# A change to a kernel

A Trainium2 kernel in raw Bass. Each change is traced through the code before it is run; then its result is given, and at the end why.

## The inputs

From the reference program:

~~~python
D_MODEL = 1024
BATCH = 1
SEQ = 512
DEPTH = 2
MLA_HEADS = 8
QK_NOPE_DIM = 64
QK_ROPE_DIM = 32
V_HEAD_DIM = 64
Q_LORA_RANK = 384
KV_LORA_RANK = 256
ROPE_THETA = 10000.0
Q_BLOCK = 128
MLA_WIDTH = MLA_HEADS * V_HEAD_DIM
POOL_WINDOWS = (2, 4, 8, 16)
POOL_GROUP_DIM = 64
POOL_WIDTH = len(POOL_WINDOWS) * POOL_GROUP_DIM
SG_HEADS = 4
SG_HEAD_DIM = 64
SG_WIDTH = SG_HEADS * SG_HEAD_DIM
SG_CHUNK = 128
D_MIX = MLA_WIDTH + POOL_WIDTH + SG_WIDTH
IN_COLS = Q_LORA_RANK + KV_LORA_RANK + QK_ROPE_DIM + POOL_WIDTH + 2 * SG_WIDTH
D_FF = -(-(8 * D_MODEL) // (3 * 256)) * 256
EPS = 1e-6
GRID_W = 64
CTX_LEN = 256
N_EVEN = (DEPTH + 1) // 2
N_ODD = DEPTH // 2
H_A = 4
DK_A = 128
DV_A = 128
H_B = 4
DK_B = 64
DV_B = 128
CONV_W = 3
CHUNK = 32
MIX_W = H_A * DV_A + H_B * DV_B
N_HEADS_C = 8
N_KV_C = 2
GROUP_C = N_HEADS_C // N_KV_C
HEAD_DIM = 128
AXIS_DIM = HEAD_DIM // 2
D_QKV_C = (N_HEADS_C + 2 * N_KV_C) * HEAD_DIM
D_FF_2 = ((8 * D_MODEL // 3 + 255) // 256) * 256
def setup_inputs(seed=0):
    out = dict(first_inputs(seed))
    for name, value in second_inputs(seed + 1).items():
        if name != "x":
            out[name + "_2"] = value
    return out
def setup_inputs(seed=0):
    import zlib
    import numpy as np
    out = dict(_drawn_inputs(seed))
    spreads = {}
    factors = {'q_norm': 8.0,
     'kv_norm': 6.834,
     'norm_g_2': 2.742,
     'hgrn_lb_2': 4.798,
     'ab_out_g_2': 8.0,
     'attn_qk_g_2': 8.0}
    for name, (base, spread) in spreads.items():
        noise = np.random.default_rng([zlib.crc32(name.encode()), seed]).standard_normal(out[name].shape)
        drawn = base * np.exp(spread * noise) if base else spread * noise
        out[name] = __import__('jax').numpy.asarray(drawn.astype(out[name].dtype))
    for name, factor in factors.items():
        out[name] = (out[name] * factor).astype(out[name].dtype)
    return out
~~~

## The kernel

This version passes the check below. Parts that the changes do not touch are left out, as marked.

~~~python
from contextlib import ExitStack, contextmanager
import numpy as np
import concourse.bass as bass
from concourse import mybir
F32 = mybir.dt.float32
F32R = mybir.dt.float32r
I32 = mybir.dt.int32
ALU = mybir.AluOpType
ACT = mybir.ActivationFunctionType
AX = mybir.AxisListType
P = 128
T = 512
# ... lines 13 to 23 left out
FT = F // P
# ... lines 25 to 31 left out
class Tally:
# ... lines 33 to 42 left out
    def at(self, engine, name, i=None):
        marks, bodies = self.known
        if not marks:
            return 1
        n, loop = marks[engine, name]
        if loop is None:
            return n
        body, times = bodies[engine, loop]
        return n + (times - 1 if i is None else i) * body
# ... lines 52 to 66 left out
    def turns(self, engine, handle, name, times, done=0):
        start = self.n.get(engine, 0)
        with handle.Fori(done, times) as i:
# ... lines 70 to 73 left out
        self.bodies[engine, name] = (body, times)
        self.n[engine] = start + body * times
def tables():
    cols = {}
    cols["ident"] = np.eye(P)
# ... lines 79 to 123 left out
    at, parts = {}, []
    for name, a in cols.items():
        a = np.ascontiguousarray(a, np.float32)
        at[name] = (sum(x.shape[1] for x in parts), a.shape[1])
        parts.append(a)
    return np.concatenate(parts, axis=1), at
def build(nc, a, out, scratch, known):
    tally = Tally(known)
    did, at, now = tally.did, tally.at, tally.now
    ctx = ExitStack()
    with ctx:
# ... lines 135 to 161 left out
        ident, ones = keep("ident", [P, P]), keep("ones", [P, P])
# ... lines 163 to 183 left out
        vtok, _ = lay(end, ("vtok", [P, 4, NH * VD], F32))
        pm, pt, send = lay(vend, ("pm", [P, 4, T], F32), ("pt", [P, 4, T], F32))
        prow, vstage = lay(vend, ("prow", [P, 2, T + 2 * PAD], F32))
        pw, pd, vr, _ = lay(vstage, ("pw", [P, 2, T + 2 * PAD], F32), ("pd", [P, 2, T], F32), ("vr", [P, 16], F32))
        vsq, _ = lay(vstage, ("vsq", [P, 4 * SGW], F32))
        qT, kend = lay(send, ("qT", [P, NH, T], F32))
        kT, end1 = lay(kend, ("kT", [P, NH, T], F32))
        posi, posf, posn, _ = lay(send, ("posi", [P, T], I32), ("posf", [P, T], F32), ("posn", [P, T], F32))
        smx, _ = lay(end1, ("smx", [P, 4, 4], F32))
        FH, FL, silu, _ = lay(stage, ("FH", [P, QUARTERS[0], T], F32R), ("FL", [P, QUARTERS[0], T], F32R), ("silu", [P, 2, T], F32))
        w_s, w_sT, b_s, w_p, sgrow, _ = lay(stage + 76 * 1024, ("w_s", [P, 4, P], F32), ("w_sT", [P, 4, P], F32), ("b_s", [1, 4 * P], F32),
                                            ("w_p", [P, 2, P], F32), ("sgrow", [P, SGW], F32))
# ... lines 196 to 200 left out
        place_r, _ = lay(lasting2 - size([P, P]) - size([P, 8, P]), ("place_r", [P, 8, P], F32R))
        silu1, _ = lay(arena, ("silu1", [P, 2, T], F32))
        FH1, FL1, ctxend = lay(lasting2, ("FH1", [P, QUARTERS[0], T], F32R), ("FL1", [P, QUARTERS[0], T], F32R))
        cH, cL, ctxT1, _ = lay(lasting2, ("cH", [P, KD, TC], F32R), ("cL", [P, KD, TC], F32R), ("ctxT1", [P, KD, TC], F32))
        ctxin2, _ = lay(lasting2, ("ctxin2", [P, 2, D], F32))
        ctxin, _ = lay(stage + 76 * 1024, ("ctxin", [P, 2, D], F32))
# ... lines 207 to 209 left out
        class Latent:
            def __init__(self):
# ... lines 212 to 243 left out
                self.y2, _ = lay(adaend, f("y2", KD, N))
        class Pass:
            def __init__(self, n, N, start):
# ... lines 247 to 250 left out
                self.y2, _ = lay(adaend, f("y2", KD, N))
                assert e <= adaend
        class ContextPass:
            def __init__(self):
# ... lines 255 to 258 left out
                self.qa, self.ga, self.gb, out, keys, self.qb, self.kb, values, e = lay(
                    ctxend, f("qa", HA, N), f("ga", HA, N), f("gb", HA, N), f("b0", HA, N), f("k0", HA, N), f("qb", 2, N), f("kb", 2, N),
# ... lines 261 to 263 left out
                self.b0, self.k0 = out, keys
# ... lines 265 to 269 left out
                self.b1, self.k1, states = lay(rows, f("b1", HA, N), f("k1", HA, N))
# ... lines 271 to 280 left out
                self.y2, _ = lay(PT_.last, f("y2", KD, N))
# ... lines 282 to 286 left out
        ctxT, _ = lay(PT_.part, ("ctxT", [P, KD, TC], F32))
# ... lines 288 to 290 left out
        j_y, _ = lay(j_end, ("j_y", [P, KD, T], F32))
        PM = Pass("m", T, lasting)
        xin, _ = lay(latents, ("xin", [P, 4, D], F32))
        xout, _ = lay(latents, ("xout", [P, 4, D], F32))
        G = [ctx.enter_context(nc.psum_tensor(f"G{i}", [P, 512], F32)) for i in range(4)]
        S = [ctx.enter_context(nc.psum_tensor(f"S{i}", [P, 512], F32)) for i in range(2)]
        M = [ctx.enter_context(nc.psum_tensor(f"M{i}", [P, 512], F32)) for i in range(2)]
        def sem(name):
            return ctx.enter_context(nc.semaphore(name))
        pe_done, act_done, dve_done = sem("pe_done"), sem("act_done"), sem("dve_done")
# ... lines 301 to 344 left out
        for name, places in (("b0", (some, most, most, range(4))), ("t", (range(8),) * 3)):
# ... lines 346 to 356 left out
        block = ctx.enter_context(nc.Block())
# ... lines 358 to 516 left out
        def _(pool):
            c0, n = a["at"]["ident"]
            pool.dma_start(ident[:, :], a["tables"][:, c0:c0 + n]).then_inc(early_loaded, 16)
# ... lines 520 to 539 left out
            cut = first["b0.gu3"]
            low_parts(0, cut)
            sides(1)
            cut1 = first["b1.o"] + 2
            low_parts(cut, cut1)
            pool.wait_ge(pe_done, at("pe", "b1.att.scores"))
            pool.dma_start(ctxin[:, :, :], a["ctx_2"][0].rearrange("(t p) d -> p t d", p=P)).then_inc(ctx_loaded, 16)
            pool.wait_ge(pe_done, at("pe", f"b1.pv{NH - 1}"))
# ... lines 548 to 554 left out
            pool.wait_ge(pe_done, at("pe", "b1.dn.last"))
# ... lines 556 to 563 left out
        EARLY = {"b1.n1": {1: (0, 1), 2: (2, 3), 3: (4, 5)}, "m.y2": {1: (0, 1), 2: (2, 3), 3: (4, 5)}, "t.y2": {2: (0, 1, 2, 3), 3: (4, 5)}}
        ADDED = {*(f"b{l}.n{i}" for l in range(DEPTH) for i in (1, 2)), "fin", "c.n1", "t.n1", "c.n2", "k.n1",
                 *(f"{n}.y{i}" for n in "ctm" for i in (1, 2))}
        @block.scalar
        def _(act):
# ... lines 569 to 727 left out
            def turned_context(half):
                for i in range(2):
                    act.wait_ge(pe_done, at("pe", f"ctx.{half}"))
                    dst = (ctxT1 if half < 2 else ctxT)[:, 4 * half % 8 + 2 * i:4 * half % 8 + 2 * i + 2, :]
                    nc.scalar.activation(dst.rearrange("p k t -> p (k t)"), S[i][:, :], ACT.Copy)\
                        .then_inc(act_done, did("act", f"ctx.{2 * half + i}"))
            def context_columns(x_fresh):
                ps, N, c = PC, TC, first["c.ab"]
                norm = lambda k0, k1: rounded("b1.n2", k1, hH, f"b1.o{KD - 1}", k0=k0)
# ... lines 737 to 739 left out
                def gate(d, j):
                    b, k = ((ps.b0, ps.k0), (ps.b1, ps.k1))[d]
# ... lines 742 to 747 left out
                for k in range(KD):
                    added_square("c.n1", k, ctxT1[:, k, :], lambda k: act.wait_ge(act_done, at("act", f"ctx.{k // 2}")))
# ... lines 750 to 755 left out
                for k in range(KD):
                    added_square("b1.n2", k, xT[:, k, :], x_fresh)
                stats_before[0] = "b1.n2.sum"
# ... lines 759 to 763 left out
                root("b1.n2", T // P, D)
# ... lines 765 to 796 left out
            def context_recurrence():
                ps, N = PC, TC
                ig, lf, mm_, bl, ra, rb, wi, wk, em = (t[0:64, :] for t in ps.rows)
                def decays(z):
                    h, d = divmod(z, 2)
                    m = f"c.A{h}{d}"
                    e1, e2, e3 = ht[:, 0, 0:N], ht[:, 1, 0:N], (ps.b0, ps.b1)[d][:, h, :]
# ... lines 804 to 809 left out
                for d, b in enumerate((ps.b0, ps.b1)):
# ... lines 811 to 867 left out
                for k in range(KD):
                    act.wait_ge(dve_done, at("dve", f"c.h{k}"))
                    if k == 0:
                        act.wait_ge(pe_done, at("pe", f"b1.up{FT - 1}"))
# ... lines 872 to 893 left out
            for l in range(DEPTH):
# ... lines 895 to 899 left out
                if l == 0:
                    hi(c + 2)
                    hi(c + 3)
                    for k in range(4):
                        added_square(f"{n}.n2", k, xT[:, k, :], x_fresh)
                    hi(c + 4)
                    stats(f"{n}.n2", KD, lambda k: xT[:, k, :], x_fresh, k0=4)
                    rounded(f"{n}.n2", KD, hH, f"{n}.o{KD - 1}", late=c + 5)
                    feed_forward(n, last=("b1.n1", lambda n, k: (xT[:, k, :], lambda k: act.wait_ge(dve_done, at("dve", f"{n}.down3.{k}")))))
# ... lines 909 to 911 left out
            def latent_columns():
# ... lines 913 to 921 left out
                for k in range(KD):
                    added_square("c.y1", k, PC.y[:, k, :], lambda k: act.wait_ge(act_done, at("act", f"c.y{k}")))
                stats_before[0] = "c.y1.sum"
                root("c.y1", TC // P, D)
                hi(c + 4)
                hi(c + 5)
                for k in range(KD):
                    added_square("c.n2", k, ctxT[:, k, :], lambda k: act.wait_ge(dve_done, at("dve", f"c.x1.{k}")))
                stats_before[0] = "c.n2.sum"
# ... lines 931 to 934 left out
                root("c.n2", TC // P, D)
                hi(c + 8)
                act.wait_ge(x_out, 16)
                rounded("c.n2", KD, PC.nH, None, TC, shift("c", 3))
# ... lines 939 to 1085 left out
            def projected(n, y, N, K, after=()):
                c = first[f"{n}.o"]
                for k in range(K):
                    act.wait_ge(pe_done, at("pe", f"{n}.o{k}"))
                    nc.scalar.activation(y[:, k, :], G[k % 4][:, 0:N], ACT.Copy).then_inc(act_done, did("act", f"{n}.y{k}"))
                    if n != "c":
                        added_square(f"{n}.y1", k, y[:, k, :], lambda k: act.wait_ge(act_done, at("act", f"{n}.y{k}")))
# ... lines 1093 to 1097 left out
            def ended(n, y, N, which):
                if which == 1:
                    stats(f"{n}.y1", KD, None, None, N, k0=KD)
                else:
                    stats(f"{n}.y2", KD, lambda k: y[:, k, :], lambda k: act.wait_ge(dve_done, at("dve", f"{n}.down3.{k}")), N, k0=6)
            def second_half(ps, x, between=iter(())):
                n, N = ps.n, ps.N
                stats(f"{n}.n2", KD, lambda k: x[:, k, :], lambda k: act.wait_ge(dve_done, at("dve", f"{n}.x1.{k}")), N)
                rounded(f"{n}.n2", KD, hH, f"{n}.o{KD - 1}", N, shift(n, 3), late=first[f"{n}.o"] + 5)
                feed_forward(n, ps.silu, N, between, (f"{n}.y2", lambda n, k: (ps.y2[:, k, :], lambda k: act.wait_ge(dve_done, at("dve", f"{n}.down3.{k}")))))
                ended(n, ps.y2, N, 2)
            for k in range(KD):
                added_square("fin", k, xT[:, k, :], lambda k: act.wait_ge(dve_done, at("dve", f"b1.down3.{k}")))
# ... lines 1111 to 1120 left out
            for k in range(KD):
                added_square("c.y2", k, PC.y2[:, k, :], lambda k: act.wait_ge(dve_done, at("dve", f"c.down3.{k}")))
            stats_before[0] = "c.y2.sum"
            projected("t", PT_.y, T, KD, ((2, lambda: root("c.y2", TC // P, D)),))
# ... lines 1125 to 1181 left out
        def _(dve):
# ... lines 1183 to 1479 left out
            def context_columns():
# ... lines 1481 to 1487 left out
                residuals("b1", 0, 2)
                added_sums("c.n1", N)
                residuals("b1", 2, 4)
                roots("c.n1", N)
                residuals("b1", 4, 6)
                dve.wait_ge(pe_done, at("pe", "c.n1.bc"))
                normed("c.n1", KD, lambda k: ctxT1[:, k, :], gain("c", 0), cH, cL, N, shift("c", 0))
                residuals("b1", 6, 8)
                added_sums("b1.n2")
                roots("b1.n2")
                tokens(ps.va, "ai", 0)
                tokens(ps.va, "ai", 1)
                dve.wait_ge(pe_done, at("pe", "b1.n2.bc"))
                for k, _ in enumerate(norming("b1.n2", KD, lambda k: xT[:, k, :], lambda k: g_ffn[:, 1, k:k + 1], hH, hL)):
# ... lines 1502 to 1521 left out
            def context_recurrence():
# ... lines 1523 to 1526 left out
                for d, (b, k) in enumerate(((ps.b0, ps.k0), (ps.b1, ps.k1))):
# ... lines 1528 to 1540 left out
                def decays(z):
                    h, d = divmod(z, 2)
                    m, b = f"A{h}{d}", (ps.b0, ps.b1)[d]
# ... lines 1544 to 1554 left out
                def decayed(z):
                    h, d = divmod(z, 2)
                    m, k, e3 = f"A{h}{d}", (ps.k0, ps.k1)[d][:, h, :], (ps.b0, ps.b1)[d][:, h, :]
# ... lines 1558 to 1571 left out
                def states_a(z):
                    h, d = divmod(z, 2)
                    m, e3, last = f"A{h}{d}", (ps.b0, ps.b1)[d][:, h, :], ends[d][1]
# ... lines 1575 to 1581 left out
                def out_a(z):
# ... lines 1583 to 1585 left out
                    if d == 0:
                        own(V.tensor_copy(ps.b0[:, h, :], M[0][:, 0:N]), f"{m}.o")
                    else:
                        own(V.tensor_tensor(ps.qa[:, h, :], ps.b0[:, h, :], M[0][:, 0:N], ALU.add), f"{m}.o")
# ... lines 1590 to 1733 left out
            for k in range(KD):
                residuals("b0", k, k + 1)
                if k:
                    added_sum("b0.n2", k - 1)
            added_sum("b0.n2", KD - 1)
            roots("b0.n2")
            dve.wait_ge(pe_done, at("pe", "b0.n2.bc"))
            normed("b0.n2", KD, lambda k: xT[:, k, :], lambda k: g_ffn[:, 0, k:k + 1], hH, hL)
            feed_forward("b0", xT, last="b1.n1")
# ... lines 1743 to 1746 left out
            feed_forward("b1", xT, T, FH1, FL1, silu1, False, context_recurrence())
# ... lines 1748 to 1754 left out
            def add_to(n, which, y, x, g, N):
                for k in range(KD):
# ... lines 1757 to 1759 left out
                    if n == "c" and which == 1:
                        dve.wait_ge(act_done, at("act", f"ctx.{4 + k // 2}"))
# ... lines 1762 to 1766 left out
            def second_half(ps, x, p, between=iter(())):
                n, N = ps.n, ps.N
                mean(f"{n}.n2", N)
                normed(f"{n}.n2", KD, lambda k: x[:, k, :], gain(p, 2), hH, hL, N, shift(p, 3))
                feed_forward(n, ps.y2, N, ps.FH, ps.FL, ps.silu, fresh=True, between=between, last=f"{n}.y2")
                added(n, 2, ps.y2, x, gain(p, 3), N)
            def own(ins, name):
                return ins.then_inc(dve_done, did("dve", f"t.{name}"))
            def latent_columns():
# ... lines 1776 to 1784 left out
                added_sums("c.y1", TC)
                tokens(ps.va, "ai", 0)
                roots("c.y1", TC)
                tokens(ps.va, "ai", 1)
                dve.wait_ge(pe_done, at("pe", "c.y1.bc"))
                add_to("c", 1, PC.y, ctxT, gain("c", 1), TC)
                added_sums("c.n2", TC)
                roots("c.n2", TC)
                dve.wait_ge(pe_done, at("pe", "c.n2.bc"))
                dve.wait_ge(x_out, 16)
                normed("c.n2", KD, lambda k: ctxT[:, k, :], gain("c", 2), PC.nH, PC.nL, TC, shift("c", 3))
# ... lines 1796 to 1814 left out
            def context_feed_forward(between):
                ps, total = PC, PC.y2
# ... lines 1817 to 2076 left out
            added("c", 2, PC.y2, ctxT, gain("c", 3), TC)
            added("t", 1, PT_.y, xT, gain("t", 1), T)
            second_half(PT_, xT, "t", key_values())
            columns("m", range(4))
            mean("m.n1")
            normed("m.n1", KD, lambda k: xT[:, k, :], gain("m", 0), hH, hL, T, shift("m", 0))
            dve.wait_ge(axial_loaded, 16 * 3)
            turned = lambda g: j_qc[:, g, :] if g < NH else j_kl[:, g - NH, :]
            def turn(i):
                for b, bank in enumerate((M[1], S[0])):
                    g = HEADS[2 * i + b]
                    dve.wait_ge(pe_done, at("pe", f"m.swap{g}"))
                    dve.wait_ge(dve_done, here())
                    t = turned(g)
                    V.tensor_tensor(ht[:, b, :], bank[:, :], sin2[:, :], ALU.mult).then_inc(dve_done, did("dve", f"m.rs{g}"))
                    V.tensor_tensor(t, t, cos2[:, :], ALU.mult).then_inc(dve_done, did("dve", f"m.rc{g}"))
                    dve.wait_ge(dve_done, here())
                    V.tensor_tensor(t, t, ht[:, b, :], ALU.add).then_inc(dve_done, did("dve", f"m.rot{g}"))
            for i in range(NH // 2 + 1):
                dve.wait_ge(act_done, at("act", f"m.p{i}.root"))
                dve.wait_ge(dve_done, here())
                V.reciprocal(ncol[:, 0:8], M[0][:, 0:8]).then_inc(dve_done, did("dve", f"m.p{i}.rec"))
                if i:
                    turn(i - 1)
                for b in range(2):
                    g = HEADS[2 * i + b]
                    gq = g_qk[:, 0:1] if g < NH else g_qk[:, 1:2]
                    dve.wait_ge(pe_done, at("pe", f"m.nb{g}"))
                    V.scalar_tensor_tensor(turned(g), turned(g), gq, S[b][:, :], ALU.mult, ALU.mult).then_inc(dve_done, did("dve", f"m.hn{g}"))
            turn(NH // 2)
            for s in range(4 * NH + 3):
                if s >= 4:
                    joint_low(s - 4)
                if s < 4 * NH:
                    dve.wait_ge(pe_done, at("pe", f"m.sc{s}"))
                    dve.wait_ge(dve_done, here())
                    col = jcol[:, s % 4, :]
                    V.tensor_reduce(col[:, 0:1], M[s % 2][:, 0:TC], AX.X, ALU.max).then_inc(dve_done, did("dve", f"m.mx{s}"))
                    V.tensor_reduce(col[:, 1:2], S[s % 2][:, :], AX.X, ALU.max).then_inc(dve_done, did("dve", f"m.mx{s}"))
                    dve.wait_ge(dve_done, here())
                    V.tensor_tensor(col[:, 2:3], col[:, 0:1], col[:, 1:2], ALU.max).then_inc(dve_done, did("dve", f"m.mx{s}"))
                    dve.wait_ge(dve_done, here())
                    V.tensor_scalar(col[:, 3:4], col[:, 2:3], -J_SCALE, None, ALU.mult).then_inc(dve_done, did("dve", f"m.nm{s}"))
                if 1 <= s <= 4 * NH:
                    q = s - 1
                    col = jcol[:, q % 4, :]
                    dve.wait_ge(act_done, at("act", f"m.exp{q}"))
                    V.tensor_tensor(col[:, 6:7], col[:, 4:5], col[:, 5:6], ALU.add).then_inc(dve_done, did("dve", f"m.sum{q}"))
                    dve.wait_ge(dve_done, here())
                    V.reciprocal(col[:, 7:8], col[:, 6:7]).then_inc(dve_done, did("dve", f"m.rs_{q}"))
                    dve.wait_ge(dve_done, here())
                    V.tensor_scalar(j_pm[:, q % 4, :], j_pm[:, q % 4, :], col[:, 7:8], None, ALU.mult).then_inc(dve_done, did("dve", f"m.pn{q}"))
                if 2 <= s <= 4 * NH + 1:
                    q = s - 2
                    dve.wait_ge(pe_done, at("pe", f"m.pt{q}"))
                    if q >= 2:
                        dve.wait_ge(pe_done, at("pe", f"m.pv{q - 2}"))
                    V.tensor_copy(j_ptj[:, q % 2, T:T + TC], G[2 * (q % 2) + 1][:, 0:TC]).then_inc(dve_done, did("dve", f"m.pt{q}"))
            joint_low(4 * NH - 1)
            added("m", 1, j_y, xT, gain("m", 1), T)
            second_half(PM, xT, "m")
            for t in range(4):
                dve.wait_ge(pe_done, at("pe", f"out.{t}"))
                V.tensor_copy(xout[:, t, 512:1024], G[2 * (t % 2) + 1][:, :]).then_inc(dve_done, did("dve", f"out.{t}"))
        @block.tensor
        def _(pe):
            mm = nc.tensor.matmul
            def three(dst, K, left, right):
                for k in range(K):
                    (lh, ll), (rh, rl) = left(k), right(k)
                    for j, (x, y) in enumerate(((lh, rh), (lh, rl), (ll, rh))):
                        last = mm(dst, x, y, start=(k == 0 and j == 0), stop=(k == K - 1 and j == 2))
                return last
            def streamed(c, groups, joint=False):
                pe.wait_ge(weights_hi, 2 * c + 2)
                for i, (dst, K, view, X, mark) in enumerate(groups):
                    for k in range(K):
                        high, low = X(k)
                        mm(dst, view(WH[c % 2], k), high, start=(k == 0 and not (joint and i)), stop=False)
                        mm(dst, view(WH[c % 2], k), low, start=False, stop=False)
                pe.wait_ge(weights_lo, 2 * c + 2)
                for i, (dst, K, view, X, mark) in enumerate(groups):
                    for k in range(K):
# ... lines 2160 to 2165 stand in the diff
                        (lh, ll), (rh, rl) = left(k), right(k)
                        for j, (x, y) in enumerate(((lh, rh), (lh, rl), (ll, rh))):
                            last = mm(dst, x, y, start=(k == 0 and j == 0 and not (joint and i)), stop=(k == K - 1 and j == 2 and not (joint and i == 0)))
                        if k == K - 1:
                            last.then_inc(pe_done, did("pe", mark))
            def came(n, k):
                pe.wait_ge(act_done, at("act", f"{n}.H{k}"))
                pe.wait_ge(dve_done, at("dve", f"{n}.L{k}"))
            def weights_of(c, view):
                return lambda k: (view(WH[c % 2], k), view(WL[c % 2], k))
            def features(H, L, cols=T):
                return lambda k: (H[:, k, 0:cols], L[:, k, 0:cols])
# ... lines 2178 to 2191 stand in the diff
                    pe.wait_ge(dve_done, at("dve", f"{n}.ad{K - 1}"))
                    for t in range(cols // P):
                        last = mm(M[0][:, t:t + 1], rstd[:, t * P:t * P + P], ones[:, 0:1], start=(t == 0), stop=(t == cols // P - 1))
                    last.then_inc(pe_done, did("pe", f"{n}.sum"))
                else:
                    column_sums(n, K, cols, M[0], 0, lambda k: f"{n}.sq{k}")
# ... lines 2198 to 2203 stand in the diff
                for t in range(dst.shape[-1] // P):
                    last = mm(dst[:, t * P:t * P + P], ncol[:, col + t:col + t + 1].broadcast_to([P, P]), ident[:, :], start=True, stop=True)
                return last
            def stats(n, K, cols=T):
                feature_sums(n, K, cols)
                spread_roots(n, cols)
            def blocks(cols):
                return lambda b: (lambda w, k: w[:, 0:KD * cols].rearrange("p (k m) -> p k m", k=KD)[:, k, b * P:b * P + P])
            def sums_after(c):
                if c in half_of and half_of[c] % 2 and half_of[c] >= 3:
                    sums(half_of[c] // 2 - 1)
            summed = [0]
            def sums(p):
                if p < summed[0]:
                    return
                summed[0] = p + 1
                _, _, vs, _, part = piece(p)
                nv = len(vs)
                pe.wait_ge(dve_done, at("dve", f"ada.{2 * p + 1}"))
                if p >= 2:
                    pe.wait_ge(dve_done, at("dve", f"ada.mod{p - 2}"))
                for b in range(4):
                    for v in range(nv):
                        last = mm((M[1], S[1])[p % 2][:, nv * b + v:nv * b + v + 1], part[:, p % 2, v, b * P:b * P + P], ones[:, 0:1], start=True, stop=True)
                last.then_inc(pe_done, did("pe", f"ada.sum{p}"))
            def feed_forward(n, N=T, FH=FH, FL=FL, freed=(), between=iter(())):
                X = features(hH, hL, N)
                side = lambda s: (lambda w, k: w[:, :].rearrange("p (t k m) -> p t k m", t=2, k=KD)[:, s, k, :])
                freed = list(freed)
                def free_banks():
                    if len(freed) >= 2:
                        for engine, name in freed[-2]:
                            pe.wait_ge({"act": act_done, "dve": dve_done}[engine], at(engine, name))
                for q, count in enumerate(QUARTERS):
                    for j in range(count):
                        t = first_tile[q] + j
                        c = first[f"{n}.gu{q}"] + j
                        groups = [(G[2 * (t % 2) + s][:, 0:N], KD, side(s), X, f"{n}.{g}{t}") for s, g in enumerate(("gate", "up"))]
                        free_banks()
                        if t == 0:
                            chunk(c)
                            opening(f"{n}.n2", KD, [(dst, weights_of(c, view), X, mark) for dst, _, view, _, mark in groups])
                        else:
                            streamed(c, groups)
                        tally.also("pe", f"used.{c}")
                        freed.append((("act", f"{n}.silu{t}"), ("dve", f"{n}.hf{t}")))
                        sums_after(c)
                        next(between, None)
                    cols = size_of[first[f"{n}.dn{q}"]] // count
                    for k in range(0, KD, 2):
                        c = first[f"{n}.dn{q}"] + k * P // cols
                        o = k * P % cols
                        free_banks()
                        b0 = (2 * (FT % 2) + k) % 4 if count == 4 else k % 4
                        lowered(c, [(G[b0 + s][:, 0:N], cols, o + s * P, f"{n}.dn{q}.{k + s}") for s in range(2)], count,
                                features(FH, FL, N), [f"{n}.FL{first_tile[q + 1] - i}" for i in (2, 1)] if k == 0 else None)
                        freed.append((("dve", f"{n}.down{q}.{k + 1}"),))
                        tally.also("pe", f"{n}.dn.last")
                        if (k + 2) * P % cols == 0:
                            tally.also("pe", f"used.{c}")
                        if count == 6:
                            sums_after(c)
                        if k == 4 and (n, q) in flush:
                            sums(flush[n, q])
                            sums(flush[n, q] + 1)
                        next(between, None)
                for _ in between:
                    pass
                for engine, name in (*freed[-2], *freed[-1]):
                    pe.wait_ge(dve_done, at(engine, name))
            def lowered(c, outs, count, X, lows, joint=False):
                part = lambda w, k, cols, o: w[c % 2][:, k * cols + o:k * cols + o + P]
                pe.wait_ge(weights_hi, 2 * c + 2)
                for ks in (range(count - 2), range(count - 2, count - 1), range(count - 1, count)):
                    if lows and ks[0] >= count - 2:
                        pe.wait_ge(dve_done, at("dve", lows[ks[0] - count]))
                    for i, (dst, cols, o, mark) in enumerate(outs):
                        for k in ks:
                            high, low = X(k)
                            mm(dst, part(WH, k, cols, o), high, start=(k == 0 and not (joint and i)), stop=False)
# ... lines 2284 to 2292 left out
            def first_mixing(l):
# ... lines 2294 to 2328 left out
                for k in range(4):
# ... lines 2330 to 2333 left out
                    if k == 2:
                        pe.wait_ge(sides_loaded, 16 * 7 * (l + 1))
                        pe.wait_ge(act_done, at("act", f"{n}.ug1"))
                        for g in range(4):
                            nc.tensor.transpose(S[0][:, g * P:g * P + P], w_s[:, g, :], ident[:, :]).then_inc(pe_done, did("pe", f"{n}.wsT"))
# ... lines 2339 to 2411 left out
            def turned_context(half, source):
                if half == 0:
                    pe.wait_ge(act_done, at("act", f"b1.exp{4 * NH - 1}"))
                elif half == 2:
                    pe.wait_ge(dve_done, at("dve", f"c.h{KD - 1}"))
                else:
                    pe.wait_ge(act_done, at("act", f"ctx.{2 * half - 1}"))
                for k in range(4):
                    for t in range(TC // P):
                        o = k % 2 * TC + t * P
                        last = nc.tensor.transpose(S[k // 2][:, o:o + P], source[:, t, (4 * half % 8 + k) * P:(4 * half % 8 + k) * P + P], ident[:, :])
                last.then_inc(pe_done, did("pe", f"ctx.{half}"))
            def turn_probs(n, s):
# ... lines 2425 to 2429 left out
                for k in range(4):
                    last = nc.tensor.transpose(G[k][:, i * P:i * P + P], pm[:, i, k * P:k * P + P], ident[:, :])
# ... lines 2432 to 2448 left out
            for k in range(KD):
                if k >= 4:
                    pe.wait_ge(dve_done, at("dve", f"x.{k - 4}"))
                for t in range(4):
                    last = nc.tensor.transpose(G[k % 4][:, t * P:t * P + P], xin[:, t, k * P:k * P + P], ident[:, :])
# ... lines 2454 to 2510 left out
            def context_recurrence():
# ... lines 2512 to 2514 left out
                def inside_a(z):
# ... lines 2516 to 2518 left out
                    for q in range(nsc):
                        last = nc.tensor.transpose(S[0][:, q * P:q * P + P], ps.e4[:, q * P:q * P + P], ident[:, :])
# ... lines 2521 to 2563 left out
                for k in range(2):
                    for q in range(nsc):
                        last = nc.tensor.transpose(S[1][:, k * N + q * P:k * N + q * P + P], ps.kb[:, k, q * P:q * P + P], ident[:, :])
# ... lines 2567 to 2572 left out
                for t, src in enumerate((ra, wk)):
                    for q in range(nsc):
                        o = (t * nsc + q) * 64
                        last = nc.tensor.transpose(S[0][:, o:o + 64], src[:, q * P:q * P + P], ident[0:64, 0:64])
# ... lines 2577 to 2640 left out
            for j in range(4):
                out_pair("b0", j)
            stats("b0.n2", KD)
            feed_forward("b0")
# ... lines 2645 to 2647 left out
            out_pair("b1", 0)
            turned_context(1, ctxin)
            out_pair("b1", 1)
            feature_sums("c.n1", KD, TC)
            out_pair("b1", 2)
            spread_roots("c.n1", TC)
            out_pair("b1", 3)
            columns(PC, cH, cL, "c.n1", [("dve", f"b1.x{k}") for k in range(4, 8)],
                    ((1, lambda: feature_sums("b1.n2", KD)), (2, lambda: spread_roots("b1.n2"))))
            feed_forward("b1", T, FH1, FL1, [[("act", f"c.k1.{j + b}") for b in range(2)] for j in (0, 2)], context_recurrence())
            def context_feed_forward(between):
# ... lines 2659 to 2668 left out
                for q, count in enumerate(QUARTERS):
                    for j in range(count):
# ... lines 2671 to 2675 left out
                        if t == 0:
                            chunk(c)
                            opening("c.n2", KD, [(dst, weights_of(c, view), X, mark) for dst, _, view, _, mark in groups], joint=True)
# ... lines 2679 to 2698 left out
            def latent_recurrence():
# ... lines 2700 to 2702 left out
                def inside_a(u):
# ... lines 2704 to 2708 left out
                    for q in range(2):
                        cut = slice(q * P, q * P + P)
                        nc.tensor.transpose(G[2][:, cut], e2[:, cut], ident[:, :])
# ... lines 2712 to 2753 left out
                for k, bank in enumerate((S[1], M[0])):
                    for q in range(4):
                        last = nc.tensor.transpose(bank[:, q * P:q * P + P], ps.kb[:, k, q * P:q * P + P], ident[:, :])
# ... lines 2757 to 2762 left out
                for bank, col, src in ((S[0], 0, ra), (S[0], TC, wk), (S[1], 0, em)):
                    for q in range(4):
                        last = nc.tensor.transpose(bank[:, col + q * 64:col + q * 64 + 64], src[:, q * P:q * P + P], ident[0:64, 0:64])
# ... lines 2766 to 2804 left out
                def turned_b(u):
# ... lines 2806 to 2812 left out
                    for q in range(2):
                        o = p * TC + q * P
                        last = nc.tensor.transpose(S[1][:, o:o + P], ps.ways[:, h % 2, 2 * half + q, :], ident[:, :])
# ... lines 2816 to 2892 left out
            def second_half(ps, between=iter(())):
                n, N = ps.n, ps.N
                stats(f"{n}.y1", KD, N)
                stats(f"{n}.n2", KD, N)
                feed_forward(n, N, ps.FH, ps.FL, between=between)
                stats(f"{n}.y2", KD, N)
# ... lines 2899 to 2907 left out
            columns(PT_, hH, hL, "t.n1", (), ((2, lambda: feature_sums("c.y1", KD, TC)), (3, lambda: spread_roots("c.y1", TC)),
                                              (5, lambda: feature_sums("c.n2", KD, TC)), (6, lambda: spread_roots("c.n2", TC))))
            context_feed_forward(latent_recurrence())
            latent_heads()
            project_out("t", T, ((2, lambda: feature_sums("c.y2", KD, TC)), (4, lambda: spread_roots("c.y2", TC))))
# ... lines 2913 to 2972 left out
            for s in range(steps + 3):
# ... lines 2974 to 2980 left out
                if 2 <= s <= steps + 1:
# ... lines 2982 to 2985 left out
                    for k in range(6):
                        bank, o = (G[2 * (q % 2)], k * P) if k < 4 else (G[2 * (q % 2) + 1], (k - 4) * P)
                        last = nc.tensor.transpose(bank[:, o:o + P], j_pm[:, q % 4, k * P:k * P + P], ident[:, :])
# ... lines 2989 to 3001 left out
            for t in range(4):
# ... lines 3003 to 3006 left out
                for k in range(KD):
                    last = nc.tensor.transpose(G[2 * (t % 2) + k // 4][:, (k % 4) * P:(k % 4) * P + P], xT[:, k, t * P:t * P + P], ident[:, :])
# ... lines 3009 to 3017 left out
    table, at = tables()
# ... lines 3019 to 3028 left out
    _, known = program(({}, {}))
# ... lines 3030 to 3032 left out
~~~

## The check

Each version is built for the chip and then run in the instruction-level simulator with its race detector on. The run must end, and the outputs must be finite and agree with the reference within bounds. A version can fail by a data race, a semaphore race, a deadlock, NaN or inf, wrong values, a read of memory that it has not written, or a refusal by the build. The simulator fills memory that was never written with NaN and refuses most reads of bytes that still belong to an earlier tile.

## Change 1, to the kernel above

~~~diff
--- before.py
+++ after.py
@@ -2160,6 +2160,7 @@
                         last = mm(dst, view(WL[c % 2], k), X(k)[0], start=False, stop=(k == K - 1 and not (joint and i == 0)))
                     last.then_inc(pe_done, did("pe", mark))
             def opening(n, K, groups, joint=False):
+                keep_busy(n, 8)
                 for k in range(K):
                     came(n, k)
                     for i, (dst, left, right, mark) in enumerate(groups):
@@ -2178,14 +2179,24 @@
             def chunk(c):
                 pe.wait_ge(weights_lo, 2 * c + 2)
             stats_before = [None]
+            AWAKE = {"b0.n2", "b1.n1", "t.n1", "t.y1", "t.n2", "t.y2", "m.n1", "m.y1", "m.n2", "m.y2"}
+            def keep_busy(n, times):
+                if n in AWAKE:
+                    if n == "t.n1":
+                        pe.wait_ge(act_done, at("act", "ctx.7"))
+                    for _ in range(times):
+                        mm(S[0][:, 0:P], ident[:, :], ident[:, :], start=True, stop=True)
             def column_sums(n, K, cols, bank, col, mark):
                 for k in range(K):
+                    if k:
+                        keep_busy(n, 1)
                     pe.wait_ge(act_done, at("act", mark(k)))
                     for t in range(cols // P):
                         last = mm(bank[:, col + t:col + t + 1], sq[:, k % 2 if K > 1 else col // (cols // P) % 2, t * P:t * P + P], ones[:, 0:1],
                                   start=(k == 0 and t == 0), stop=(k == K - 1 and t == cols // P - 1))
                     last.then_inc(pe_done, did("pe", mark(k)))
             def feature_sums(n, K, cols=T):
+                keep_busy(n, 8)
                 if stats_before[0]:
                     pe.wait_ge(dve_done, at("dve", stats_before[0]))
                 if n in ADDED:
@@ -2198,6 +2209,7 @@
                     tally.also("pe", f"{n}.sum")
                 stats_before[0] = f"{n}.rec"
             def spread_roots(n, cols=T):
+                keep_busy(n, 2)
                 pe.wait_ge(dve_done, at("dve", f"{n}.rec"))
                 to_all(M[1][:, 0:cols], 0).then_inc(pe_done, did("pe", f"{n}.bc"))
             def to_all(dst, col):
~~~

### Trace

1. The hunks in order.
- `opening` gains `keep_busy(n, 8)`.
- `AWAKE` names ten norms. `keep_busy` issues `mm(S[0][:, 0:P], ident, ident, start=True, stop=True)` `times` times, and for `t.n1` it first waits on `act_done` for `ctx.7`.
- `column_sums` calls it once for each k > 0, ahead of the `act_done` wait.
- `feature_sums` calls it with 8, ahead of its waits.
- `spread_roots` calls it with 2, ahead of the `.rec` wait.
The only new writes are to S[0] columns 0:128, 512 bytes per partition of one bank. No increment is added.

2. Is the operand legal? `ident` is [P, P] from `keep`, and `transpose` and `to_all` already use it as a matmul operand. K=128, M=128, N=128 fp32 lies in one 2 KiB bank. `ident` is loaded under `early_loaded`. The input transposes `transpose(G[k % 4]..., xin..., ident)` read it on PE before `b0.n2`, the earliest name in the set. The bytes are written and finite.

3. Do semaphore counts move? The dummy has no `then_inc` and no `did`, so every `at("pe", ...)` value stays. The new wait is a `wait_ge` on a count from the tally, against a monotone counter. Nothing here gives a semaphore race.

4. Can `start=True` spoil an open sum? The Trainium skill's PSUM page says it clears written bits for the whole bank over the written quadrants, so all of S[0] is affected. For `b0.n2`, `column_sums` holds its open group in M[0] while a dummy runs at k=1, at a middle k=4 and at k=7. M[0] is a different bank and keeps its bits. In `feature_sums` the calls come before the first M[0] matmul, and in `spread_roots` they come before M[1] is written. In `opening` they come before k=0, so even a group placed in S[0] would begin afterwards.

5. Could a dummy destroy S[0] data still awaited around `b0` and `b1.n1`? Feed-forward matmuls use G[0..3]; `sums(p)` uses `(M[1], S[1])[p % 2]`, never S[0]. `b1.n1` follows the b0 feed-forward, which leaves S[0] alone. Earlier S[0] contents in layer 0 (`wsT`, scores) feed the mixed features consumed by `out_pair` ahead of `stats("b0.n2")`. The exact waits are in left-out lines.

6. `t.n1`: `turned_context(3)` puts its transposes into S[0] and S[1]. ScalarE copies them as `ctx.{2 * half + i}`, so S[0] is read by `ctx.6` and S[1] by `ctx.7`. Both increment `act_done` on one FIFO engine, so reaching `ctx.7` includes `ctx.6`. The added wait closes this reader.

7. Does that wait create a cycle? `ctx.7` needs PE's `ctx.3`, which needs `ctx.5`, then `ctx.2`, then `c.h7`. A deadlock would need PE to issue `turned_context(3)` after the first `t.n1` call, or ScalarE to place `ctx.7` behind something needing `t.n1`. The order in 2899 to 2907 is left out. No printed line shows such an order.

8. `t.y1` and `t.n2`: the recurrence turns data in S[0] and reads it to form heads, which `project_out("t", ...)` consumes. The c.y2 statistics inserted there use M[0] and M[1]. The printed feed-forward adds no S[0] reader.

9. `t.y2`: `second_half(PT_, ...)` runs `key_values()` between tiles, possibly through S[0]. `feed_forward` ends with `for _ in between: pass` and then waits for the last `down3` marks on `dve_done`. VectorE work issued before `down3.7` is covered by that count. ScalarE copies issued before the last `silu` are covered through `hf`, the low parts and `down3`. A copy after that silu would not be covered by that silu's count alone. The PE side of `key_values` is left out, so this stays the least certain place.

10. `m.n1` comes before the rotations and scores that put data in S[0], since its features feed those projections. `m.y1` comes after the scores. With NH=8, S[0]'s last score is s=30, read by `m.mx30` and the exponential. `m.pn30` waits `m.exp30`, and the transposes of q=30 need normalised rows. Their PV result must exist before projection, so both readers are finished. `m.n2` and `m.y2` have only G, M and dummy traffic around them.

11. No certain fault is found. The riskiest access is the first dummy write for `t.n1` over the turned context, closed by `pe.wait_ge(act_done, at("act", "ctx.7"))`. The `t.y2` write rests on the ending waits on `down3`. The forecast is a pass, with a data race on S[0] as the leading alternative and a cycle through `ctx.7` next.

Verdict before the run: it passes the check (chance of passing: 75 in 100).

### Result

The version passed the check. It also gave the right result on a Trainium2 chip.

## Why change 1 passed

A near version failed with a data race:

~~~text
PsumBankConflict: PSUM bank conflict (core 0): Activation READ(S0) and the earlier PE WRITE(S0) both use PSUM bank 4, partitions 0-31, and nothing orders them: the earlier instruction is PE instruction #6557 and engine Activation is only synchronized with PE instructions through #6549.
Prior Instruction I-20742 :  PE Matmult out=[dt.float32@S0_set:[[512, 128], [1, 128]]] in=[dt.float32@ident_63_set:[[128, 128], [1, 128]], dt.float32@ident_63_set:[[128, 128], [1, 128]]] start_tensor_calc=True stop_tensor_calc=True tile_size=(128, 128) tile_position=(0, 0) 
[cut]
~~~

From that version to this one:

~~~diff
--- before.py
+++ after.py
@@ -2183,4 +2183,6 @@
             def keep_busy(n, times):
                 if n in AWAKE:
+                    if n == "t.n1":
+                        pe.wait_ge(act_done, at("act", "ctx.7"))
                     for _ in range(times):
                         mm(S[0][:, 0:P], ident[:, :], ident[:, :], start=True, stop=True)
~~~

The weakest point is the first dummy matmul of `t.n1`. `turned_context(3)` transposes into `S[k // 2]`, and ScalarE then copies `S[i][:, :]` out, so `ctx.6` reads S[0] and `ctx.7` reads S[1]. The dummies write `S[0][:, 0:P]` on PE. The added `pe.wait_ge(act_done, at("act", "ctx.7"))` holds them until both copies are counted.

The near version differs only by lacking that wait. Its message names a PE write from `ident` with output rows of 128 columns in S0, which is the dummy, against an Activation read of S0, likely the `ctx.6` copy. Activation is ordered with PE only through #6549, and the write is #6557, eight later. That fits the last of the 8 dummies in `feature_sums` if #6549 is the last transpose (inferred).

The rule comes from the message and from the Trainium skill's PSUM page: two engines must not touch one bank and quadrant at once, whatever the columns. Open sums are safe because they sit in M[0], a different bank from the one that `start=True` clears. For the other norms, the S[0] readers are partly in left-out lines, and the pass is what supports them.

The trace in hindsight. Step 6 decided it: the added wait orders the S[0] copy before the dummies. Step 4 is false where it says "For `b0.n2`, `column_sums` holds its open group in M[0] while a dummy runs at k=1". `ADDED` holds every `b{l}.n{i}`, so `b0.n2` takes the branch with one wait on `ad{K - 1}` and never calls `column_sums`. Of the ten names in `AWAKE`, only `t.n2`, `m.n1` and `m.n2` are outside `ADDED` and get the dummy per k. The conclusion about M[0] stands.

Steps 5, 7, 8 and 9 rested partly on left-out lines. The run settles step 7's doubt about a cycle through `ctx.7`, and in the simulator step 9's about `key_values`.

To carry over. When filler matmuls are added to keep TensorE busy, list at each call site the last reader of the bank they write on another engine, and find the PE wait that covers it; a result nobody reads still collides as a write.
